# A change to a kernel

A Trainium2 kernel in Tile. Each change is traced through the code before it is run; then its result is given, and at the end why.

## The inputs

From the reference program:

~~~python
D_MODEL = 1024
BATCH = 1
SEQ = 512
DEPTH = 2
A_HEADS = 4
A_DK = 128
A_DV = 128
A_KD = A_HEADS * A_DK
A_WIDTH = A_HEADS * A_DV
A_CHUNK = 64
B_Q_HEADS = 8
B_KV_HEADS = 2
B_HEAD_DIM = 64
B_WIDTH = B_Q_HEADS * B_HEAD_DIM
B_KV_WIDTH = B_KV_HEADS * B_HEAD_DIM
WINDOW = 128
ROPE_DIM = B_HEAD_DIM // 4
ROPE_THETA = 500000.0
AB_IN_WIDTH = 2 * A_KD + 2 * A_WIDTH + B_WIDTH + 2 * B_KV_WIDTH
AB_OUT_WIDTH = A_WIDTH + B_WIDTH
POOL_WINDOWS = (2, 4, 8, 16)
POOL_GROUPS = 4
POOL_GROUP = D_MODEL // POOL_GROUPS
D_FF = 2816
CONV_WIDTH = 3
N_EVEN = (DEPTH + 1) // 2
N_ODD = DEPTH // 2
ALPHA = (2.0 * DEPTH) ** 0.25
BETA = (8.0 * DEPTH) ** -0.25
LN_EPS = 1e-5
RMS_EPS = 1e-6
F32 = jnp.float32
CTX_LEN = 256
GRID_W = 64
N_EVEN_2 = (DEPTH + 1) // 2
N_ODD_2 = DEPTH // 2
N_MOD = 6
EPS = 1e-6
MIX_WIDTH = D_MODEL
FOURIER_WIDTH = MIX_WIDTH // 2
FOURIER_GROUPS = 4
FOURIER_GROUP_DIM = FOURIER_WIDTH // FOURIER_GROUPS
GLA_HEADS = 4
GLA_DV = GLA_VAL_WIDTH // GLA_HEADS
def setup_inputs(seed=0):
    out = dict(first_inputs(seed))
    for name, value in second_inputs(seed + 1).items():
        if name != "x":
            out[name + "_2"] = value
    return out
def setup_inputs(seed=0):
    import zlib
    import numpy as np
    out = dict(_drawn_inputs(seed))
    spreads = {}
    factors = {'hgrn_norm_g': 8.0,
     'attn_sinks': 8.0,
     'pool_scale': 8.0,
     'ffn_conv_b': 8.0,
     'g_norm_mix_2': 3.739,
     'g_norm_ffn_2': 3.175,
     'g_norm_final_2': 2.723,
     'g_gla_out_2': 7.183,
     'g_q_2': 8.0,
     'g_k_2': 8.0,
     'b_ffn_conv_2': 3.739}
    for name, (base, spread) in spreads.items():
        noise = np.random.default_rng([zlib.crc32(name.encode()), seed]).standard_normal(out[name].shape)
        drawn = base * np.exp(spread * noise) if base else spread * noise
        out[name] = __import__('jax').numpy.asarray(drawn.astype(out[name].dtype))
    for name, factor in factors.items():
        out[name] = (out[name] * factor).astype(out[name].dtype)
    return out
~~~

## The kernel

This version passes the check below. Parts that the changes do not touch are left out, as marked.

~~~python
# ... lines 1 to 4 stand in the diff
import concourse.tile as tile
from concourse import mybir
F32 = mybir.dt.float32
F32R = mybir.dt.float32r
I32 = mybir.dt.int32
U8 = mybir.dt.uint8
AF = mybir.ActivationFunctionType
ALU = mybir.AluOpType
PSUM = bass.MemoryType.PSUM
P = 128
D = 1024
KD = 8
T = 512
TC = 256
# ... lines 19 to 21 left out
LN_EPS = 1e-5
EPS = 1e-6
# ... lines 24 to 36 left out
def constants():
# ... lines 38 to 49 left out
    sw = np.zeros((P, 256), np.float32)
# ... lines 51 to 79 left out
    rs = np.ones((P, T), np.float32)
# ... lines 81 to 89 left out
def layout(inp):
# ... lines 91 to 127 left out
    a["g_q"] = vec_layout(g("g_q_2"))[:, 0].copy()
    a["g_k"] = vec_layout(g("g_k_2"))[:, 0].copy()
# ... lines 130 to 136 left out
    return {k: np.ascontiguousarray(v) for k, v in a.items()}
DEBUG = dict(h0a=(128,8,512),oa=(128,4,512),ob=(128,4,512),h0b=(128,8,512),h1b=(128,8,512))
# ... lines 139 to 145 stand in the diff
        self.nc = tc.nc
        self.A = A
        self.n = 0
    def nm(self, s):
        self.n += 1
        return f"{s}_{self.n}"
    def pool(self, es, name, bufs=1, **kw):
        return es.enter_context(self.tc.tile_pool(name=name, bufs=bufs, **kw))
    def t(self, pool, shape, tag, dt=F32, bufs=None):
# ... lines 155 to 161 stand in the diff
        lh, ll = l
        rh, rl = r
        self.mm(out, lh, rh, start, False)
        self.mm(out, lh, rl, False, False)
        self.mm(out, ll, rh, False, stop)
    def mark(self, s):
        MARKS.append((int(self.nc.get_next_instruction_name().split("-")[1]), s))
# ... lines 169 to 176 left out
    def load_mask(self, name, pool=None):
        r = self.raw(self.A[name].rearrange("p a b -> p (a b)"), 1024)
        t = self.t(pool or self.cp, [P, 8, P], "c_" + name, U8)
        self.nc.vector.tensor_copy(t.rearrange("p a b -> p (a b)"), r[:, :1024])
        return t
    def setup(self, es):
        nc = self.nc
        self.cp = self.pool(es, "cp")
        self.wp = self.pool(es, "wp")
        self.xp = self.pool(es, "xp")
# ... lines 187 to 201 stand in the diff
        for _ in range(n):
            while self.fillers:
                try:
                    next(self.fillers[0])
                    break
                except StopIteration:
                    self.fillers.pop(0)
    def drain(self):
        while self.fillers:
            self.tick()
    def raw(self, src, n=2048):
        t = self.t(self.wp, [P, 2048], "raw", bufs=NRAW)
# ... lines 214 to 221 left out
    def piece(self, src, nk=KD):
        r = self.raw(src, nk * 256)[:, :nk * 256].rearrange("p (k c) -> p k c", c=256)
        return lambda j: self.split2(r[:, :, j * P:(j + 1) * P], nk)
# ... lines 225 to 231 left out
    def mod_third(self, M, pad, w, bias, ncol, g):
        nc = self.nc
        acc = self.ps()
        for k in range(KD):
            r = self.raw(w[k * P:(k + 1) * P, g * 2048:(g + 1) * 2048])
            with self.tc.high_priority():
                for q in range(4):
                    self.mm(acc[32 * q:32 * q + 32, :], pad[:, k, :], r[:, q * 512:(q + 1) * 512],
                            k == 0, k == KD - 1, skip_group_check=True, tile_position=(0, 32 * q))
            if k < KD - 1:
                yield
        row = self.nt()
        nc.vector.tensor_copy(row, acc)
        tp = self.ps((P, 4, P))
        for b in range(4):
            nc.tensor.transpose(tp[:, b, :], row[:, b * P:(b + 1) * P], self.ident)
        for i in range(ncol):
            o = M[:, i, g * 16:(g + 1) * 16].rearrange("p (q b) -> p b q", b=4)
            nc.vector.tensor_tensor(out=o, in0=tp[:, :, i::32],
                                    in1=bias[:, g * 16:(g + 1) * 16].rearrange("p (q b) -> p b q", b=4), op=ALU.add)
# ... lines 252 to 320 stand in the diff
                nc.vector.scalar_tensor_tensor(out=t, in0=X[:, k, c0:c0 + n], scalar=A[:, k:k + 1], in1=rs,
                                               op0=ALU.mult, op1=ALU.mult)
            self.finish(oh[:, k, c0:c0 + n], ol[:, k, c0:c0 + n], t, B[:, k:k + 1])
    def finish(self, oh, ol, t, b):
        nc = self.nc
        nc.scalar.activation(oh, t, AF.Identity, bias=b)
        nc.vector.scalar_tensor_tensor(out=ol, in0=t, scalar=b, in1=oh.bitcast(F32), op0=ALU.add, op1=ALU.subtract)
    def split(self, oh, ol, src):
        self.nc.scalar.copy(oh, src)
# ... lines 330 to 335 stand in the diff
            nc.gpsimd.tensor_scalar(out=x, in0=x, scalar1=A[:, k:k + 1], scalar2=B[:, k:k + 1], op0=ALU.mult, op1=ALU.add)
    def hpair(self, n=T):
        return (self.t(self.xp, [P, KD, n], "hH", F32R), self.t(self.xp, [P, KD, n], "hL", F32R))
    def proj(self, ps, w, h, nk=KD):
        for k in range(nk):
            self.mm3(ps, [x[:, k, :] for x in w], [x(k) if callable(x) else x[:, k, :] for x in h], k == 0, k == nk - 1)
    def projT(self, w, h, c0=0, n=T, nk=KD):
        ps = self.ps((P, n))
        self.proj(ps, w, [x[:, :, c0:c0 + n] for x in h], nk)
        return ps
    def pieceK(self, src):
        r = self.raw(src)[:, :].rearrange("p (k c) -> p k c", c=256)
        return [self.split2(r[:, 4 * j:4 * j + 4, :], 4, 256) for j in range(2)]
    def projN(self, src, hs, put):
        ws = self.pieceK(src)
        n = len(hs)
        pss = [self.ps((P, 256)) for _ in range(n)]
        for j in range(2):
            for c in range(n):
                o = pss[c]
                for k in range(4):
                    l, r = [x[:, 4 * j + k, :] for x in hs[c]], [x[:, k, :] for x in ws[j]]
                    st, sp = j == 0 and k == 0, j == 1 and k == 3
                    self.mm3(o, l, r, st, sp)
        for i, ps in enumerate(pss):
            put(i, ps)
    def add_out(self, X, d, c0, n, ps, gv):
# ... lines 363 to 395 stand in the diff
        gmax = max(b - a for a, b in groups)
        with ExitStack() as es:
            gp = self.pool(es, self.nm("ffn"), reuse_waits="tile")
            def finish(f, g, f0, o, n, pu, pv):
                t = gate(gp, f, pu, pv, n)
                self.split(g[0][:, f - f0, o:o + n], g[1][:, f - f0, o:o + n], t)
            def up_group(f0, f1, first):
                g = (self.t(gp, [P, gmax, tot], "gH", F32R, bufs=2), self.t(gp, [P, gmax, tot], "gL", F32R, bufs=2))
                f = f0
                if first:
# ... lines 406 to 408 left out
                    for i in range(nf2):
                        pc = self.piece(up[f0 + i])
# ... lines 411 to 423 left out
                for f in range(f, f1):
                    pc = self.piece(up[f])
# ... lines 426 to 434 left out
            def down_group(f0, f1, g):
                nf = f1 - f0
                for c in range(4):
                    pc = self.piece(dn[c, :, f0:f1, :], nf)
# ... lines 439 to 447 left out
            def last_down(gs):
                f0, f1 = gs[0][0], gs[-1][1]
                nf = f1 - f0
                per = 8 // nf
                ws = []
                for c in range(4):
                    r = self.raw(dn[c, :, f0:f1, :], nf * 256)[:, :nf * 256].rearrange("p (k c) -> p k c", c=256)
                    ws.append(r)
                H = {}
                for d0 in range(0, KD, per):
                    h = self.t(self.wp, [P, 1024], "wh", F32R, bufs=NW)
                    l = self.t(self.wp, [P, 1024], "wl", F32R, bufs=NW)
                    for d in range(d0, d0 + per):
                        o = (d - d0) * nf * P
                        vw = [x[:, o:o + nf * P].rearrange("p (k c) -> p k c", c=P) for x in (h, l)]
                        r = ws[d // 2][:, :, (d % 2) * P:(d % 2 + 1) * P]
                        nc.scalar.copy(vw[0], r)
                        nc.vector.tensor_tensor(out=vw[1], in0=r, in1=vw[0].bitcast(F32), op=ALU.subtract)
                        H[d] = vw
                fs = [(g, f) for a, b, g in gs for f in range(b - a)]
                o = 0
# ... lines 469 to 482 stand in the diff
            for i, (f0, f1) in enumerate(groups):
                g = up_group(f0, f1, i == 0)
# ... lines 485 to 496 stand in the diff
                                               in1=t[:, sh:], op0=ALU.mult, op1=ALU.add)
            nc.scalar.activation(t, t, AF.Silu)
            nc.vector.tensor_tensor(out=t, in0=t, in1=pv, op=ALU.mult)
            return t
        return gate
    def gate2(self, l):
        nc = self.nc
        cw, cb = self.cw2, self.cb2
        def conv(t, ps, f, n):
            nc.scalar.activation(t, ps, AF.Identity, scale=cw[:, l, 1, f:f + 1], bias=cb[:, l, f:f + 1])
            nc.vector.scalar_tensor_tensor(out=t[:, 1:], in0=ps[:, :n - 1], scalar=cw[:, l, 0, f:f + 1],
                                           in1=t[:, 1:], op0=ALU.mult, op1=ALU.add)
# ... lines 509 to 516 stand in the diff
            nc.vector.tensor_tensor(out=t, in0=t, in1=u, op=ALU.mult)
            return t
        return gate
    def head_out(self, dst, o, g, sil, n):
# ... lines 521 to 532 stand in the diff
    def rope_tables(self, C, S):
        nc = self.nc
        pi = self.t(self.np, [P, T], "nt", I32, bufs=NT)
        nc.sync.dma_start(pi, self.A["pos"].rearrange("(o t) -> o t", o=1).broadcast_to([P, T]))
        a, k = self.nt(), self.nt()
# ... lines 538 to 541 left out
        nc.vector.tensor_scalar(out=k, in0=k, scalar1=magic, scalar2=None, op0=ALU.add)
        nc.vector.tensor_scalar(out=k, in0=k, scalar1=-magic, scalar2=None, op0=ALU.add)
# ... lines 544 to 551 left out
        nc.scalar.activation(C, a, AF.Sin, scale=0.5)
# ... lines 553 to 567 left out
    def even1(self, h, X, gv, kind, st):
        nc = self.nc
        A = self.A
        win = A["w_in"]
        sl = lambda j: slice(j * T, (j + 1) * T)
        with ExitStack() as es:
            self.mark("hgrnP")
            ep = self.pool(es, "hgrn", reuse_waits="tile")
# ... lines 576 to 585 left out
            def gates(pr):
# ... lines 587 to 589 left out
                pc = self.piece(win[2 + pr])
                for j in range(2):
# ... lines 592 to 595 left out
                    nc.scalar.activation(k, ps, AF.Sigmoid, scale=-1.0)
                    nc.vector.tensor_scalar(out=f, in0=f, scalar1=om[:, hd:hd + 1], scalar2=lb[:, hd:hd + 1],
                                            op0=ALU.mult, op1=ALU.add)
                    nc.vector.tensor_scalar(out=k, in0=k, scalar1=om[:, hd:hd + 1], scalar2=None, op0=ALU.mult)
                pc = self.piece(win[pr])
                for j in range(2):
                    nc.scalar.copy(q[pr][:, sl(j)], self.projT(pc(j), h))
                self.tick(2)
            gates(0)
            for j in range(2):
                self.projN(win[4 + j], [[x[:, :, c * P:(c + 1) * P] for x in h] for c in range(4)],
# ... lines 607 to 613 stand in the diff
                    nc.scalar.activation(sag[:, pr * 2 + j, :], self.projT(pc(j), h), AF.Silu)
                self.tick()
# ... lines 616 to 628 stand in the diff
            cat = lambda k: [x[:, k % 4, :] for x in (catA, catB)[k // 4]]
            yield from self.outproj(A["w_out"], cat, X, gv, T, kind, st)
    def hgrn_head(self, cp, hd, PI, kk, q, v, sil, dst):
        nc = self.nc
        n = T
        att = self.t(cp, [P, 4, P], "att")
        SE = self.t(cp, [P, n], "SE")
        Qs = [self.t(cp, [P, n], f"lvQ{i}") for i in range(2)]
        Ks = [self.t(cp, [P, n], f"lvK{i}") for i in range(2)]
# ... lines 638 to 674 left out
        for c in range(3):
            sp = self.ps((P, P))
            self.mm(sp, kn[:, c, :], vs(c), True, True)
            S = self.t(cp, [P, P], f"S{c}")
# ... lines 679 to 690 left out
    def swa_inputs(self, h, es):
        nc = self.nc
        win = self.A["w_in"]
        self.mark("swaP")
        sp = self.pool(es, "swa", reuse_waits="tile")
        C, S = self.t(sp, [P, T], "C"), self.t(sp, [P, T], "S")
        self.rope_tables(C, S)
        qr = self.t(sp, [P, 4, T], "qr")
        kr = self.t(sp, [P, T], "kr")
        kp = [[self.t(sp, [P, T], f"kp{a}{b}") for b in range(2)] for a in range(2)]
        vd = self.t(sp, [P, 4, 2, 2, 64], "vd")
        def rope(dst, ps):
            x = self.nt()
            nc.scalar.copy(x, ps)
            rot = self.ps()
            self.mm(rot, self.perm, x, True, True)
            y = self.nt()
            nc.vector.tensor_tensor(out=y, in0=S, in1=rot, op=ALU.mult)
            nc.gpsimd.tensor_tensor(out=x, in0=x, in1=C, op=ALU.mult)
            nc.vector.tensor_tensor(out=dst, in0=x, in1=y, op=ALU.add)
        pc = self.piece(win[10])
        rope(kr, self.projT(pc(0), h))
        vT = self.nt()
        nc.scalar.copy(vT, self.projT(pc(1), h))
        for a in range(2):
            for b in range(2):
                nc.gpsimd.memset(kp[a][b][64 * (1 - b):64 * (1 - b) + 64, :], 0.0)
                nc.scalar.copy(kp[a][b][64 * b:64 * b + 64, :], kr[64 * a:64 * a + 64, :])
        vt = self.ps((P, 4, P))
        for c in range(4):
            nc.tensor.transpose(vt[:, c, :], vT[:, c * P:(c + 1) * P], self.ident)
        for b in range(2):
            nc.scalar.copy(vd[:, :, :, b, :], vt.rearrange("p c (k d) -> p c k d", k=2))
        for j2 in range(2):
            pc = self.piece(win[8 + j2])
            for j in range(2):
                rope(qr[:, j2 * 2 + j, :], self.projT(pc(j), h))
            self.tick(2)
        return sp, qr, kp, vd
    def swa(self, sw, catB, es):
        nc = self.nc
        sp, qr, kp, vd = sw
        for blk in range(4):
            lo = 0 if blk else P
            nk = 2 if blk else 1
            nm = self.t(sp, [P, 8], "nm", bufs=2)
# ... lines 737 to 774 left out
    def first_block(self, X):
        nc = self.nc
        A = self.A
# ... lines 778 to 782 left out
        self.ident = self.t(self.cp0, [P, P], "ident")
        nc.sync.dma_start(self.ident, A["k_ident"])
        self.mark("mod0")
        for _ in third(0, 0):
# ... lines 787 to 807 left out
        self.apply(h, X, 0, T, A0, m(0, 0), None)
        for k in range(KD):
# ... lines 810 to 812 left out
        st = {}
        vec = None
        for c0 in self.even1(h, X, m(0, 2), "ln", st):
            if c0 == 0:
                self.drain()
                self.mark("ln0a")
# ... lines 819 to 825 stand in the diff
        self.fillers += [third(1, 0), third(1, 1), third(1, 2)]
# ... lines 827 to 843 stand in the diff
            raw = self.raw(A["pool_w"].rearrange("p a b c -> p (a b c)")).rearrange("p (g k c) -> p g k c", g=4, k=2)
            W = [self.split2(raw[:, 2 * i:2 * i + 2].rearrange("p g k c -> p (g k) c"), 4, 256) for i in range(2)]
            for i, c0 in enumerate((0, 256)):
                for k in range(KD):
# ... lines 848 to 850 left out
                    nc.vector.scalar_tensor_tensor(out=x, in0=X[:, k, c0:c0 + 256], scalar=a[:, k:k + 1], in1=rss[i],
                                                   op0=ALU.mult, op1=ALU.mult)
                    nc.scalar.activation(x, x, AF.Identity, bias=b[:, k:k + 1])
# ... lines 854 to 856 left out
                    eng = nc.gpsimd if g == 3 else nc.vector
# ... lines 858 to 866 left out
                    nc.vector.scalar_tensor_tensor(out=cur, in0=cur, scalar=1.0 / w, in1=x, op0=ALU.mult, op1=ALU.subtract)
                    self.split(cat[0][:, k, c0:c0 + 256], cat[1][:, k, c0:c0 + 256], cur)
                self.ln_residual(X, c0, 256, ga, ba, rss[i])
                for d in range(KD):
                    g, j = d // 2, d % 2
                    ps = self.ps((P, 256))
                    for k in range(2):
# ... lines 874 to 880 stand in the diff
                self.ln_mid(h, X, c0, vec, st)
        self.dump("h1b", h[0].bitcast(F32))
        self.mark("ffn1_1")
# ... lines 884 to 899 stand in the diff
        A = self.A
        nch = n // P
        win = A["w_ei"]
        with ExitStack() as es:
            self.mark(f"e2P{n}")
            gp = self.pool(es, self.nm("even2"), reuse_waits="tile")
            zr = self.t(gp, [P, KD, 16], "zr")
            nc.sync.dma_start(zr, A["w_ez"])
            zH = self.t(self.wp, [P, 1024], "wh", F32R, bufs=NW).rearrange("p (k c) -> p k c", c=P)
            zL = self.t(self.wp, [P, 1024], "wl", F32R, bufs=NW).rearrange("p (k c) -> p k c", c=P)
# ... lines 910 to 919 left out
            pc = self.piece(win[2])
            for j in range(2):
                nc.scalar.mul(q[:, j, :], self.projT(pc(j), h, 0, n), 0.125)
            pc = self.piece(win[3])
# ... lines 924 to 930 left out
            for p2 in range(2):
                pc = self.piece(win[p2])
# ... lines 933 to 942 left out
            for pr in range(2):
                pc = self.piece(win[6 + pr])
# ... lines 945 to 947 left out
            cat = [self.cat_tile("hL", n), self.cat_tile("hH", n)]
# ... lines 949 to 973 left out
    def gla_pair(self, es0, pr, q, k_, v, zT, sr, cat, n, states, last):
        nc = self.nc
        nch = n // P
        tt = nc.vector.tensor_tensor
        ch = lambda x: x.rearrange("p (c t) -> p c t", t=P)
        with ExitStack() as es:
            gp = self.pool(es, self.nm("gla"), reuse_waits="tile")
# ... lines 981 to 1001 left out
            cs, cb = cum
# ... lines 1003 to 1047 left out
            for d in range(2):
# ... lines 1049 to 1065 left out
                S = None if states is None else states[pr][d]
                Sl = {}
                order = range(nch) if d == 0 else range(nch - 1, -1, -1)
                for i, c in enumerate(order):
# ... lines 1070 to 1078 left out
                    for hh in range(2):
                        s_ = slice(64 * hh, 64 * hh + 64)
                        src = ps[s_, hh * P:(hh + 1) * P]
# ... lines 1082 to 1086 left out
                    S = S2
                Ss.append(Sl)
                fin.append(S)
            for hh in range(2):
                hd = pr * 2 + hh
                op = self.ps((P, nch, P))
                for c in range(nch):
                    terms = [(v[:, c, hd * P:(hd + 1) * P], att[:, c, hh, :])]
                    for d in range(2):
                        if Ss[d][c] is not None:
                            terms.append((Ss[d][c], Qp[d][:, hh, c * P:(c + 1) * P]))
                    for i, (l_, r_) in enumerate(terms):
                        self.mm(op[:, c, :], l_, r_, i == 0, i == len(terms) - 1)
                self.head_out((cat[0][:, hd, :], cat[1][:, hd, :]), op.rearrange("p c t -> p (c t)"),
                              self.g_gla[:, hd:hd + 1], sr[:, hd, :], n)
        return fin
    def qk(self, dst, ps, g, n, C=None, S=None):
# ... lines 1104 to 1117 stand in the diff
        nc.vector.tensor_tensor(out=dst, in0=x, in1=y, op=ALU.add)
    def attention(self, h, hc, X, gv, st):
        nc = self.nc
        A = self.A
        wq = A["w_qkv"]
        NK = TC + T
        with ExitStack() as es:
            self.mark("attnP")
            ap = self.pool(es, "attn", reuse_waits="tile")
# ... lines 1127 to 1134 stand in the diff
            for j in range(2):
                w = pc(j)
                self.qk(kT[:, j, TC:], self.projT(w, h), self.g_k, T, C, S)
                self.qk(kT[:, j, :TC], self.projT(w, hc, 0, TC), self.g_k, TC)
            hs = [[x[:, :, c * P:(c + 1) * P] for x in hc] for c in range(2)] + \
                [[x[:, :, c * P:(c + 1) * P] for x in h] for c in range(4)]
            self.projN(wq[5], hs, lambda c, ps: nc.scalar.copy(v[:, c, :], ps))
            for p2 in range(4):
                pc = self.piece(wq[p2])
                for j in range(2):
                    self.qk(q[:, p2 * 2 + j, :], self.projT(pc(j), h), self.g_q, T, C, S)
# ... lines 1146 to 1152 stand in the diff
                Ps = self.t(sp, [P, 4, NK], "P", bufs=2)
                mx = self.t(sp, [P, 4, 2], "mx", bufs=2)
                sm = self.t(sp, [P, 4, 2], "sm", bufs=2)
                for b in range(4):
                    pss = []
                    for i in range(2):
                        ps = self.ps((P, 384))
                        self.mm(ps, q[:, hd, b * P:(b + 1) * P], kT[:, g, i * 384:(i + 1) * 384], True, True)
                        nc.vector.reduce_max(mx[:, b, i:i + 1], ps, axis=mybir.AxisListType.X)
                        pss.append(ps)
                    nc.vector.tensor_tensor(out=mx[:, b, 0:1], in0=mx[:, b, 0:1], in1=mx[:, b, 1:2], op=ALU.max)
                    nc.vector.tensor_scalar(out=mx[:, b, 0:1], in0=mx[:, b, 0:1], scalar1=-sc, scalar2=None, op0=ALU.mult)
                    for i in range(2):
                        nc.scalar.activation(Ps[:, b, i * 384:(i + 1) * 384], pss[i], AF.Exp, scale=sc,
                                             bias=mx[:, b, 0:1], accum_out=sm[:, b, i:i + 1])
                    nc.vector.tensor_tensor(out=sm[:, b, 0:1], in0=sm[:, b, 0:1], in1=sm[:, b, 1:2], op=ALU.add)
# ... lines 1169 to 1172 left out
                for kb in range(6):
                    tp = self.ps((P, 4, P))
                    for b in range(4):
                        nc.tensor.transpose(tp[:, b, :], Ps[:, b, kb * P:(kb + 1) * P], self.ident)
                    pt = self.nt()
                    nc.scalar.copy(pt, tp.rearrange("p b q -> p (b q)"))
# ... lines 1179 to 1184 stand in the diff
        nc = self.nc
        A = self.A
        for n in ("k_fd", "k_reset", "cw2", "cb2", "g_mix", "g_ffn", "g_fin", "b_gate", "g_gla", "g_q", "g_k"):
            setattr(self, n.removeprefix("k_"), self.load(n))
        self.bmask = self.load_mask("k_bmask")
        self.wgate = self.t(self.cp, [P, 2, 256], "wgate")
# ... lines 1191 to 1194 left out
        self.M2 = [self.t(self.cp, [P, 2, 48], f"M2_{l}") for l in range(2)]
        self.Xc = self.t(self.cp, [P, KD, TC], "Xc")
        nc.sync.dma_start(self.Xc, A["ctxT"])
        return lambda l, g: self.mod_third(self.M2[l], pad, A["mod2"][l], m2b[:, l], 2, g)
    def second_block(self, X):
        nc = self.nc
        A = self.A
        self.drain()
        M = self.M2
        Xc = self.Xc
        m = lambda l, c, i: M[l][:, c, i * KD:(i + 1) * KD]
        def av(g, l, c, i):
            o = self.v("A2")
            nc.vector.scalar_tensor_tensor(out=o, in0=m(l, c, i), scalar=1.0, in1=g, op0=ALU.add, op1=ALU.mult)
# ... lines 1209 to 1223 stand in the diff
        for c0, _ in self.even2(h, X, m(0, 0, 2), T, states, True, "rms", st):
            if c0 == 0:
                self.mark("n21")
                h = self.hpair()
            self.rms(h, X, c0, ax, m(0, 0, 3), st)
# ... lines 1229 to 1235 stand in the diff
            self.mark("ffn2_0")
            h2 = hc2 = None
            for Xs, c0 in self.ffn(A["up2_0"], A["dn2_0"], [(h, X, m(0, 0, 5), T), (hc, Xc, m(0, 1, 5), TC)], gr,
                                   self.gate2(0), "rms", st):
                if Xs is X:
                    if h2 is None:
                        self.drain()
                        ax = av(self.g_mix[:, 1], 1, 0, 1)
                        ac = av(self.g_mix[:, 1], 1, 1, 1)
                        h2 = self.hpair()
                    self.rms(h2, X, c0, ax, m(1, 0, 0), st[id(X)])
                else:
                    hc2 = (self.t(p, [P, KD, TC], "hcH", F32R), self.t(p, [P, KD, TC], "hcL", F32R))
                    self.rms(hc2, Xc, 0, ac, m(1, 1, 0), st[id(Xc)])
            st = {}
            ax = av(self.g_ffn[:, 1], 1, 0, 4)
            first = True
            for c0 in self.attention(h2, hc2, X, m(1, 0, 2), st):
                if first:
                    self.mark("n22")
                    h = self.hpair()
                    first = False
# ... lines 1258 to 1267 stand in the diff
                                               op0=ALU.mult, op1=ALU.mult)
            nc.sync.dma_start(A["out"][:, :, c0:c0 + 256], X[:, :, c0:c0 + 256])
            self.mark("ffn2_1")
def body(nc, tc, A):
    with ExitStack() as es:
        k = K(tc, A)
        k.setup(es)
        X = k.t(k.xp, [P, KD, T], "X")
        k.cp0 = k.cp
        k.cp = k.pool(es, "cp1")
        k.es = es
# ... lines 1279 to 1284 left out
    A = {n: nc.dram_tensor(n, a.shape, mybir.dt.from_np(a.dtype), kind="ExternalInput").ap() for n, a in arrays.items()}
# ... lines 1286 to 1291 left out
~~~

## The check

Each version is built for the chip and then run in the instruction-level simulator with its race detector on. The run must end, and the outputs must be finite and agree with the reference within bounds. A version can fail by a data race, a semaphore race, a deadlock, NaN or inf, wrong values, a read of memory that it has not written, or a refusal by the build. The simulator fills memory that was never written with NaN and refuses most reads of bytes that still belong to an earlier tile. Tile gives a tile its slot at its first write; tiles of one tag take their slots in the order in which the code first writes them, while other ready work may be reordered; a deadlock over slots is found when the kernel is built.

## Change 1, to the kernel above

~~~diff
--- before.py
+++ after.py
@@ -1,4 +1,4 @@
-from contextlib import ExitStack
+from contextlib import ExitStack, contextmanager
 import numpy as np
 import concourse.bass as bass
 import concourse.bacc as bacc
@@ -139,7 +139,8 @@
 MARKS = []
 NRAW = 2
 NW = 4
-NT = 7
+NT = 5
+NPS = dict(ps=6, ss=2)
 class K:
     def __init__(self, tc, A):
         self.tc = tc
@@ -155,7 +156,7 @@
         kw = {} if bufs is None else {"bufs": bufs}
         return pool.tile(shape, dt, tag=tag, name=self.nm(tag), **kw)
     def ps(self, shape=(P, 512), tag="ps"):
-        return self.psum.tile(list(shape), F32, tag=tag, bufs=dict(ps=6, ss=2)[tag], name=self.nm(tag))
+        return self.psum.tile(list(shape), F32, tag=tag, bufs=NPS[tag], name=self.nm(tag))
     def mm(self, out, l, r, start, stop, **kw):
         self.nc.tensor.matmul(out, l, r, start=start, stop=stop, **kw)
     def mm3(self, out, l, r, start, stop):
@@ -187,15 +188,12 @@
         self.np = self.pool(es, "np")
         self.psum = self.pool(es, "psum", 1, space=PSUM)
         self.fillers = []
-        self.ones = self.t(self.cp, [P, P], "ones")
-        nc.vector.memset(self.ones, 1.0 / D)
-        self.ones128 = self.t(self.cp, [P, P], "ones128")
-        nc.vector.memset(self.ones128, 1.0 / P)
-        self.eps = {}
-        for v in (LN_EPS, EPS):
-            e = self.t(self.cp, [P, 1], "eps%g" % v)
-            nc.vector.memset(e, v)
-            self.eps[v] = e
+        self.bn = None
+        for name, w, v in (("ones", P, 1.0), ("ones768", P, 1.0 / 768), ("colD", 1, 1.0 / D), ("col128", 1, 1.0 / P),
+                           ("mhalf", 4, -0.5)):
+            t = self.t(self.cp, [P, w], name)
+            nc.vector.memset(t, v)
+            setattr(self, name, t)
     def nt(self, n=512):
         return self.t(self.np, [P, 512], "nt", bufs=NT)[:, :n]
     def tick(self, n=1):
@@ -252,69 +250,101 @@
         yield
     def v(self, tag, n=KD):
         return self.t(self.cp, [P, n], self.nm("v" + tag))
-    def rstd(self, ms, eps, n):
-        nc = self.nc
-        a = self.nt(n)
-        y = self.nt(n)
-        nc.scalar.activation(a, ms, AF.Ln, bias=self.eps[eps])
-        nc.scalar.activation(y, a, AF.Exp, scale=-0.5)
-        nc.scalar.activation(a, y, AF.Square)
-        nc.vector.scalar_tensor_tensor(out=a, in0=ms, scalar=eps, in1=a, op0=ALU.add, op1=ALU.mult)
-        nc.vector.tensor_scalar(out=a, in0=a, scalar1=-0.5, scalar2=1.5, op0=ALU.mult, op1=ALU.add)
-        nc.vector.tensor_tensor(out=y, in0=y, in1=a, op=ALU.mult)
-        return y
-    def stat(self, st, kind, X, d, c0, n):
-        nc = self.nc
-        x = X[:, d, c0:c0 + n]
-        if kind == "rms":
-            q = self.nt(n)
-            nc.scalar.activation(q, x, AF.Square)
-            x = q
-        key = c0
-        if key not in st:
-            st[key] = [x, None]
-        elif st[key][1] is None:
-            s = self.nt(n)
-            nc.gpsimd.tensor_tensor(out=s, in0=st[key][0], in1=x, op=ALU.add)
-            st[key][1] = s
+    def spread(self, col, nch):
+        nc = self.nc
+        dg = self.t(self.np, [P, 4, P], "dg", bufs=2)[:, :nch, :]
+        nc.vector.tensor_tensor(out=dg, in0=self.ident.rearrange("p (o q) -> p o q", o=1).to_broadcast([P, nch, P]),
+                                in1=col.rearrange("p (c o) -> p c o", o=1).to_broadcast([P, nch, P]), op=ALU.mult)
+        b = self.ps((P, nch * P), "ss")
+        self.mm(b, self.ones, dg.rearrange("p c q -> p (c q)"), True, True)
+        return b
+    def power(self, col, nch):
+        r = self.t(self.np, [P, 4], "rc", bufs=2)[:, :nch]
+        self.nc.gpsimd.tensor_tensor(out=r, in0=col, in1=self.mhalf[:, :nch], op=ALU.pow)
+        return r
+    def token_sums(self, terms, scale):
+        n = terms[0][0].shape[-1]
+        o = self.ps((P, len(terms), n // P), "ss")
+        for i, ts in enumerate(terms):
+            for c in range(n // P):
+                for j, t in enumerate(ts):
+                    self.mm(o[:, i, c:c + 1], t[:, c * P:(c + 1) * P], scale, j == 0, j == len(ts) - 1)
+        return o
+    def feat_rstd(self, sq, n):
+        nch = n // P
+        o = self.token_sums([[sq]], self.col128)
+        c = self.t(self.np, [P, 4], "cc", bufs=2)[:, :nch]
+        self.nc.vector.tensor_scalar(out=c, in0=o[:, 0], scalar1=EPS, scalar2=None, op0=ALU.add)
+        return self.spread(self.power(c, nch), nch)
+    @contextmanager
+    def norm_pool(self):
+        with self.tc.tile_pool(name=self.nm("bn"), bufs=1, reuse_waits="tile") as p:
+            old, self.bn = self.bn, p
+            yield
+            self.bn = old
+    def norm(self, kind, X, c0, n=256):
+        return dict(kind=kind, X=X, c0=c0, n=n, s=None, q=[None, None], one=[None, None])
+    def square_sum(self, st, d):
+        nc = self.nc
+        q = self.t(self.bn, [P, 256], "sq", bufs=4)
+        nc.scalar.activation(q, st["X"][:, d, st["c0"]:st["c0"] + st["n"]], AF.Square)
+        i = d % 2
+        if st["q"][i] is None:
+            st["q"][i] = self.t(self.bn, [P, 256], "s2", bufs=4)
+            st["one"][i] = q
         else:
-            s = st[key][1]
-            nc.gpsimd.tensor_tensor(out=s, in0=s, in1=x, op=ALU.add)
-    def stats(self, kind, X, c0, n, st=None):
-        nc = self.nc
-        if st is None:
-            st = {}
-            for d in range(KD):
-                self.stat(st, kind, X, d, c0, n)
-        m = self.ps((P, n), "ss")
-        self.mm(m, self.ones, st[c0][1], True, True)
-        if kind == "rms":
-            return self.rstd(m, EPS, n)
-        acc = [None, None]
-        prev = [None, None]
+            in0 = st["q"][i] if st["one"][i] is None else st["one"][i]
+            (nc.vector if i == 0 else nc.gpsimd).tensor_tensor(out=st["q"][i], in0=in0, in1=q, op=ALU.add)
+            st["one"][i] = None
+    def norm_add(self, st, d):
+        nc = self.nc
+        X, c0, n = st["X"], st["c0"], st["n"]
+        x = lambda k: X[:, k, c0:c0 + n]
+        if st["kind"] == "rms":
+            self.square_sum(st, d)
+            return
+        if d == 1:
+            st["s"] = self.t(self.bn, [P, 256], "s1", bufs=2)
+            nc.gpsimd.tensor_tensor(out=st["s"], in0=x(0), in1=x(1), op=ALU.add)
+        elif d > 1:
+            if d > 5:
+                nc.vector.tensor_tensor(out=x(d), in0=x(d), in1=st["m"], op=ALU.subtract)
+            nc.gpsimd.tensor_tensor(out=st["s"], in0=st["s"], in1=x(d), op=ALU.add)
+        if d == 5:
+            m = st["m"] = self.ps((P, n), "ss")
+            self.mm(m, self.ones768, st["s"], True, True)
+            for k in range(6):
+                nc.vector.tensor_tensor(out=x(k), in0=x(k), in1=m, op=ALU.subtract)
+                self.square_sum(st, k)
+            nc.vector.scalar_tensor_tensor(out=st["s"], in0=m, scalar=-6.0, in1=st["s"], op0=ALU.mult, op1=ALU.add)
+        if d > 5:
+            self.square_sum(st, d)
+    def norm_end(self, st):
+        nc = self.nc
+        X, c0, n = st["X"], st["c0"], st["n"]
+        nch = n // P
+        cc = self.t(self.np, [P, 4], "cc", bufs=2)
+        if st["kind"] == "rms":
+            o = self.token_sums([st["q"]], self.colD)
+            c = cc[:, :nch]
+            nc.vector.tensor_scalar(out=c, in0=o[:, 0], scalar1=EPS, scalar2=None, op0=ALU.add)
+            return self.spread(self.power(c, nch), nch)
+        o = self.token_sums([[st["s"]], st["q"]], self.colD)
+        m, c = cc[:, :nch], cc[:, 2:2 + nch]
+        nc.vector.tensor_copy(m, o[:, 0])
+        mb = self.spread(m, nch)
+        nc.vector.tensor_tensor(out=c, in0=m, in1=m, op=ALU.mult)
+        nc.vector.scalar_tensor_tensor(out=c, in0=o[:, 1], scalar=LN_EPS, in1=c, op0=ALU.add, op1=ALU.subtract)
+        rb = self.spread(self.power(c, nch), nch)
         for k in range(KD):
             x = X[:, k, c0:c0 + n]
-            nc.vector.tensor_tensor(out=x, in0=x, in1=m, op=ALU.subtract)
-            q = self.nt(n)
-            nc.scalar.activation(q, x, AF.Square)
-            i = 0 if k < 5 else 1
-            eng = nc.vector if i == 0 else nc.gpsimd
-            if prev[i] is None:
-                prev[i] = q
-            elif acc[i] is None:
-                acc[i] = q
-                eng.tensor_tensor(out=q, in0=prev[i], in1=q, op=ALU.add)
-            else:
-                eng.tensor_tensor(out=acc[i], in0=acc[i], in1=q, op=ALU.add)
-        ms = self.ps((P, n), "ss")
-        self.mm(ms, self.ones, acc[0], True, False)
-        self.mm(ms, self.ones, acc[1], False, True)
-        return self.rstd(ms, LN_EPS, n)
+            nc.vector.tensor_tensor(out=x, in0=x, in1=mb, op=ALU.subtract)
+        return rb
     def apply(self, out, X, c0, n, A, B, rs):
         nc = self.nc
         oh, ol = out
         for k in range(KD):
-            t = self.nt(n)
+            t = self.nt(n) if rs is None else self.t(self.bn, [P, 256], "ap", bufs=3)[:, :n]
             if rs is None:
                 nc.vector.tensor_scalar(out=t, in0=X[:, k, c0:c0 + n], scalar1=A[:, k:k + 1], scalar2=None, op0=ALU.mult)
             else:
@@ -330,6 +360,9 @@
         self.nc.vector.tensor_tensor(out=ol, in0=src, in1=oh.bitcast(F32), op=ALU.subtract)
     def ln_residual(self, X, c0, n, A, B, rs):
         nc = self.nc
+        rc = self.t(self.bn, [P, 256], "rs", bufs=2)[:, :n]
+        nc.scalar.copy(rc, rs)
+        rs = rc
         for k in range(KD):
             x = X[:, k, c0:c0 + n]
             nc.gpsimd.tensor_tensor(out=x, in0=x, in1=rs, op=ALU.mult)
@@ -363,33 +396,34 @@
         x = X[:, d, c0:c0 + n]
         self.nc.vector.scalar_tensor_tensor(out=x, in0=ps, scalar=gv[:, d:d + 1], in1=x, op0=ALU.mult, op1=ALU.add)
     def outproj(self, src, cat, X, gv, n, kind, st):
-        nh = n // 2 if n == T else n
-        todo = []
-        for cb in range(4):
-            pc = self.piece(src[cb])
-            for j in range(2):
-                d = cb * 2 + j
-                w = pc(j)
-                if d < 6:
-                    ps = self.ps((P, n))
+        with self.norm_pool():
+            nh = 256
+            todo = []
+            for c0 in range(0, n, nh):
+                st[c0] = self.norm(kind, X, c0)
+            for cb in range(4):
+                pc = self.piece(src[cb])
+                for j in range(2):
+                    d = cb * 2 + j
+                    w = pc(j)
+                    if d < 6:
+                        ps = self.ps((P, n))
+                        for k in range(KD):
+                            self.mm3(ps, [x[:, k, :] for x in w], cat(k), k == 0, k == KD - 1)
+                        self.add_out(X, d, 0, n, ps, gv)
+                        for c0 in range(0, n, nh):
+                            self.norm_add(st[c0], d)
+                    else:
+                        todo.append((d, w))
+                    self.tick()
+            for c0 in range(0, n, nh):
+                for d, w in todo:
+                    ps = self.ps((P, nh))
                     for k in range(KD):
-                        self.mm3(ps, [x[:, k, :] for x in w], cat(k), k == 0, k == KD - 1)
-                    self.add_out(X, d, 0, n, ps, gv)
-                    if kind:
-                        for c0 in range(0, n, nh):
-                            self.stat(st, kind, X, d, c0, nh)
-                else:
-                    todo.append((d, w))
-                self.tick()
-        for c0 in range(0, n, nh):
-            for d, w in todo:
-                ps = self.ps((P, nh))
-                for k in range(KD):
-                    self.mm3(ps, [x[:, k, :] for x in w], [x[:, c0:c0 + nh] for x in cat(k)], k == 0, k == KD - 1)
-                self.add_out(X, d, c0, nh, ps, gv)
-                if kind:
-                    self.stat(st, kind, X, d, c0, nh)
-            yield c0
+                        self.mm3(ps, [x[:, k, :] for x in w], [x[:, c0:c0 + nh] for x in cat(k)], k == 0, k == KD - 1)
+                    self.add_out(X, d, c0, nh, ps, gv)
+                    self.norm_add(st[c0], d)
+                yield c0
     def ffn(self, up, dn, segs, groups, gate, kind, st, nticks=1, nlast=1):
         nc = self.nc
         tot = sum(s[3] for s in segs)
@@ -469,14 +503,14 @@
                 for h, X, gv, n in segs:
                     nh = min(n, 256)
                     for c0 in range(0, n, nh):
+                        st[id(X)][c0] = self.norm(kind, X, c0)
                         for d in range(KD):
                             ps = self.ps((P, nh))
                             for i, (g, f) in enumerate(fs):
                                 self.mm3(ps, [x[:, i, :] for x in H[d]], [x[:, f, o + c0:o + c0 + nh] for x in g],
                                          i == 0, i == nf - 1)
                             self.add_out(X, d, c0, nh, ps, gv)
-                            if kind:
-                                self.stat(st[id(X)], kind, X, d, c0, nh)
+                            self.norm_add(st[id(X)][c0], d)
                         yield X, c0
                     o += n
             prev = []
@@ -485,12 +519,13 @@
                 if prev and i < len(groups) - nlast + 1:
                     down_group(*prev.pop())
                 prev.append((f0, f1, g))
-            yield from last_down(prev)
+            with self.norm_pool():
+                yield from last_down(prev)
     def gate1(self, l):
         nc = self.nc
         cw, cb = self.cw1, self.cb1
         def gate(gp, f, pu, pv, n):
-            t = self.t(gp, [P, n], f"t{n}", bufs=2)
+            t = self.t(gp, [P, T], "t", bufs=2)[:, :n]
             nc.scalar.activation(t, pu, AF.Identity, scale=cw[:, l, 2, f:f + 1], bias=cb[:, l, f:f + 1])
             for j, sh in ((1, 1), (0, 2)):
                 nc.vector.scalar_tensor_tensor(out=t[:, sh:], in0=pu[:, :n - sh], scalar=cw[:, l, j, f:f + 1],
@@ -509,8 +544,8 @@
             nc.vector.scalar_tensor_tensor(out=t[:, :n - 1], in0=ps[:, 1:], scalar=cw[:, l, 2, f:f + 1],
                                            in1=t[:, :n - 1], op0=ALU.mult, op1=ALU.add)
         def gate(gp, f, pg, pv, n):
-            t = self.t(gp, [P, n], f"t{n}", bufs=2)
-            u = self.t(gp, [P, n], f"u{n}", bufs=2)
+            t = self.t(gp, [P, T], "t", bufs=2)[:, :n]
+            u = self.t(gp, [P, T], "u", bufs=2)[:, :n]
             conv(t, pg, f, n)
             nc.scalar.activation(t, t, AF.Silu)
             conv(u, pv, NF + f, n)
@@ -521,12 +556,11 @@
         nc = self.nc
         sq = self.nt(n)
         nc.scalar.activation(sq, o, AF.Square)
-        ms = self.ps((P, n))
-        self.mm(ms, self.ones128, sq, True, True)
-        rs = self.rstd(ms, EPS, n)
-        nc.vector.scalar_tensor_tensor(out=rs, in0=o, scalar=g, in1=rs, op0=ALU.mult, op1=ALU.mult)
-        nc.vector.tensor_tensor(out=rs, in0=rs, in1=sil, op=ALU.mult)
-        self.split(dst[0], dst[1], rs)
+        rs = self.feat_rstd(sq, n)
+        y = self.nt(n)
+        nc.vector.scalar_tensor_tensor(out=y, in0=sil, scalar=g, in1=rs, op0=ALU.mult, op1=ALU.mult)
+        nc.vector.tensor_tensor(out=y, in0=y, in1=o, op=ALU.mult)
+        self.split(dst[0], dst[1], y)
     def cat_tile(self, tag, n):
         t = self.t(self.xp, [P, 2, 4, n], tag, F32R)
         return t[:, 0], t[:, 1]
@@ -607,7 +641,8 @@
                            lambda c, ps: nc.scalar.copy(v[:, c, j * 256:(j + 1) * 256], ps))
                 self.tick()
             gates(1)
-            sw = self.swa_inputs(h, es)
+            es2 = es.enter_context(ExitStack())
+            sw = self.swa_inputs(h, es2)
             for pr in range(2):
                 pc = self.piece(win[6 + pr])
                 for j in range(2):
@@ -616,13 +651,14 @@
             self.mark("hgrnC")
             catA = self.cat_tile("hH", T)
             catB = self.cat_tile("hL", T)
-            cp = self.pool(es, "hgrnc", reuse_waits="tile")
+            cp = self.pool(es2, "hgrnc", reuse_waits="tile")
             for hd in range(4):
                 self.hgrn_head(cp, hd, PI[hd // 2][:, sl(hd % 2)], kk[hd // 2][:, sl(hd % 2)], q[hd // 2][:, sl(hd % 2)], v,
                                sag[:, hd, :], (catA[0][:, hd, :], catA[1][:, hd, :]))
                 self.tick(2)
             self.mark("swaC")
             self.swa(sw, catB, es)
+            es2.close()
             self.dump("oa", catA[0].bitcast(F32))
             self.dump("ob", catB[0].bitcast(F32))
             self.mark("out1")
@@ -819,7 +855,7 @@
                 vec = scaled(0, 0, m(0, 4), m(0, 3))
                 h = self.hpair()
             self.ln_mid(h, X, c0, vec, st)
-        groups = [(0, 3), (3, 6), (6, 9), (9, 12), (12, 15), (15, 18), (18, 20), (20, 22)]
+        groups = [(0, 6), (6, 12), (12, 18), (18, 22)]
         self.dump("h0b", h[0].bitcast(F32))
         self.cp = self.pool(self.es, "cp2", reuse_waits="tile")
         third2 = self.second_setup()
@@ -827,17 +863,18 @@
         st = {id(X): {}}
         self.mark("ffn1_0")
         rss = []
-        for _, c0 in self.ffn(A["up1_0"], A["dn1_0"], [(h, X, m(0, 5), T)], groups, self.gate1(0), "ln", st, nlast=2):
+        for _, c0 in self.ffn(A["up1_0"], A["dn1_0"], [(h, X, m(0, 5), T)], groups, self.gate1(0), "ln", st):
             if c0 == 0:
                 self.drain()
-            rss.append(self.stats("ln", X, c0, 256, st[id(X)]))
+            rss.append(self.norm_end(st[id(X)][c0]))
         self.mark("pool")
         a, b, ga, ba = scaled(0, 1, m(1, 1), m(1, 0))
         gsc = self.v("gs")
         nc.vector.tensor_tensor(out=gsc, in0=m(1, 2), in1=self.pool_s, op=ALU.mult)
         vec = scaled(1, 0, m(1, 4), m(1, 3))
-        st = {}
+        st = {c0: self.norm("ln", X, c0) for c0 in (0, 256)}
         with ExitStack() as es:
+            es.enter_context(self.norm_pool())
             tp = self.pool(es, "pm", reuse_waits="tile")
             hh = self.t(tp, [P, KD, T], "ph")
             cat = (self.t(tp, [P, KD, T], "pcH", F32R), self.t(tp, [P, KD, T], "pcL", F32R))
@@ -874,7 +911,7 @@
                         self.mm3(ps, [x[:, 2 * (g % 2) + k, j * P:(j + 1) * P] for x in W[g // 2]],
                                  [x[:, 2 * g + k, c0:c0 + 256] for x in cat], k == 0, k == 1)
                     self.add_out(X, d, c0, 256, ps, gsc)
-                    self.stat(st, "ln", X, d, c0, 256)
+                    self.norm_add(st[c0], d)
             self.mark("ln1a")
             h = self.hpair()
             for c0 in (0, 256):
@@ -884,16 +921,20 @@
         st = {id(X): {}}
         self.fillers += [third2(0, i) for i in range(3)]
         self.third2 = third2
-        for _, c0 in self.ffn(A["up1_1"], A["dn1_1"], [(h, X, m(1, 5), T)], groups, self.gate1(1), "ln", st, nlast=2):
-            rs = self.stats("ln", X, c0, 256, st[id(X)])
+        for _, c0 in self.ffn(A["up1_1"], A["dn1_1"], [(h, X, m(1, 5), T)], groups, self.gate1(1), "ln", st):
+            rs = self.norm_end(st[id(X)][c0])
             self.ln_residual(X, c0, 256, self.ln_g[:, 1, 1], self.ln_b[:, 1, 1], rs)
     def ln_mid(self, h, X, c0, vec, st):
         a, b, ga, ba = vec
-        rs = self.stats("ln", X, c0, 256, st)
+        rs = self.norm_end(st[c0])
         self.apply(h, X, c0, 256, a, b, rs)
         self.ln_residual(X, c0, 256, ga, ba, rs)
     def rms(self, h, X, c0, A, B, st=None, n=256):
-        rs = self.stats("rms", X, c0, n, st)
+        if st is None:
+            st = {c0: self.norm("rms", X, c0)}
+            for d in range(KD):
+                self.norm_add(st[c0], d)
+        rs = self.norm_end(st[c0])
         self.apply(h, X, c0, n, A, B, rs)
     def even2(self, h, X, gv, n, states, last, kind, st):
         nc = self.nc
@@ -1104,14 +1145,14 @@
         nc = self.nc
         sq = self.nt(n)
         nc.scalar.activation(sq, ps, AF.Square)
-        ms = self.ps((P, n))
-        self.mm(ms, self.ones128, sq, True, True)
-        rs = self.rstd(ms, EPS, n)
+        x = self.nt(n)
+        nc.scalar.activation(x, ps, AF.Identity, scale=g)
+        rs = self.feat_rstd(sq, n)
         if C is None:
-            nc.vector.scalar_tensor_tensor(out=dst, in0=ps, scalar=g, in1=rs, op0=ALU.mult, op1=ALU.mult)
+            nc.vector.tensor_tensor(out=dst, in0=x, in1=rs, op=ALU.mult)
             return
-        x, y = rs, self.nt(n)
-        nc.vector.scalar_tensor_tensor(out=x, in0=ps, scalar=g, in1=rs, op0=ALU.mult, op1=ALU.mult)
+        y = self.nt(n)
+        nc.vector.tensor_tensor(out=x, in0=x, in1=rs, op=ALU.mult)
         nc.vector.tensor_tensor(out=y[0:64], in0=x[64:], in1=S[64:], op=ALU.mult)
         nc.vector.tensor_tensor(out=y[64:], in0=x[0:64], in1=S[0:64], op=ALU.mult)
         nc.gpsimd.tensor_tensor(out=x, in0=x, in1=C, op=ALU.mult)
@@ -1127,8 +1168,10 @@
             kT = self.t(ap, [P, 2, NK], "kT")
             v = self.t(ap, [P, 6, 256], "v")
             q = self.t(ap, [P, 8, T], "q")
-            C = self.t(ap, [P, T], "axC")
-            S = self.t(ap, [P, T], "axS")
+            es3 = es.enter_context(ExitStack())
+            rp = self.pool(es3, "attn_r", reuse_waits="tile")
+            C = self.t(rp, [P, T], "axC")
+            S = self.t(rp, [P, T], "axS")
             nc.sync.dma_start(C, A["k_axC"])
             nc.sync.dma_start(S, A["k_axS"])
             pc = self.piece(wq[4])
@@ -1146,7 +1189,9 @@
                 self.tick()
             cat = self.hpair()
             self.mark("attnC")
-            sp = self.pool(es, "attn_s", reuse_waits="tile")
+            es3.close()
+            es2 = es.enter_context(ExitStack())
+            sp = self.pool(es2, "attn_s", reuse_waits="tile")
             sc = float(P) ** -0.5
             for hd in range(8):
                 g = hd // 4
@@ -1179,6 +1224,7 @@
                     self.mm(op, v[:, kb, g * P:(g + 1) * P], pt, kb == 0, kb == 5)
                 self.split(cat[0][:, hd, :], cat[1][:, hd, :], op)
                 self.tick()
+            es2.close()
             self.mark("ao")
             yield from self.outproj(A["w_ao"], lambda k: [x[:, k, :] for x in cat], X, gv, T, "rms", st)
     def second_setup(self):
@@ -1209,15 +1255,19 @@
             return o
         self.mark("ctxn")
         hc = self.hpair(TC)
-        self.rms(hc, Xc, 0, av(self.g_mix[:, 0], 0, 1, 1), m(0, 1, 0))
+        with self.norm_pool():
+            self.rms(hc, Xc, 0, av(self.g_mix[:, 0], 0, 1, 1), m(0, 1, 0))
         stc = {}
         for c0, fin in self.even2(hc, Xc, m(0, 1, 2), TC, None, False, "rms", stc):
             states = fin
+            rsc = self.t(self.cp, [P, TC], "rsc")
+            nc.scalar.copy(rsc, self.norm_end(stc[0]))
         self.mark("n20")
         h = self.hpair()
         ax = av(self.g_mix[:, 0], 0, 0, 1)
-        for c0 in (0, 256):
-            self.rms(h, X, c0, ax, m(0, 0, 0))
+        with self.norm_pool():
+            for c0 in (0, 256):
+                self.rms(h, X, c0, ax, m(0, 0, 0))
         st = {}
         ax = av(self.g_ffn[:, 0], 0, 0, 4)
         ac = av(self.g_ffn[:, 0], 0, 1, 4)
@@ -1229,7 +1279,8 @@
         with ExitStack() as es:
             p = self.pool(es, "hcf", reuse_waits="tile")
             hc = (self.t(p, [P, KD, TC], "hcH", F32R), self.t(p, [P, KD, TC], "hcL", F32R))
-            self.rms(hc, Xc, 0, ac, m(0, 1, 3), stc)
+            with self.norm_pool():
+                self.apply(hc, Xc, 0, TC, ac, m(0, 1, 3), rsc)
             gr = [(0, 2), (2, 4)] + [(i, i + 3) for i in range(4, 22, 3)]
             st = {id(X): {}, id(Xc): {}}
             self.fillers += [self.third2(1, i) for i in range(3)]
@@ -1258,10 +1309,10 @@
                 self.rms(h, X, c0, ax, m(1, 0, 3), st)
         st = {id(X): {}}
         self.mark("ffn2_1")
-        for _, c0 in self.ffn(A["up2_1"], A["dn2_1"], [(h, X, m(1, 0, 5), T)], [(0, 3), (3, 6), (6, 9), (9, 12), (12, 15), (15, 18), (18, 20), (20, 22)],
-                              self.gate2(1), "rms", st, nlast=2):
+        for _, c0 in self.ffn(A["up2_1"], A["dn2_1"], [(h, X, m(1, 0, 5), T)], [(0, 6), (6, 12), (12, 18), (18, 22)],
+                              self.gate2(1), "rms", st):
             self.mark("nf")
-            rs = self.stats("rms", X, c0, 256, st[id(X)])
+            rs = self.norm_end(st[id(X)][c0])
             for k in range(KD):
                 x = X[:, k, c0:c0 + 256]
                 nc.vector.scalar_tensor_tensor(out=x, in0=x, scalar=self.g_fin[:, k:k + 1], in1=rs,
~~~

### Trace

1. The diff, in order.
- Constants: NT goes 7 to 5, and NPS keeps ps=6, ss=2.
- `setup`: the eps tiles go. `ones768`, `colD`, `col128` and `mhalf` arrive.
- Statistics: `rstd`, `stat` and `stats` become `spread`, `power`, `token_sums`, `feat_rstd`, `norm_pool`, `norm`, `square_sum`, `norm_add` and `norm_end`. New tags are dg, rc, cc (np pool) and sq=4, s2=4, s1=2, ap=3, rs=2 (bn pool). The returned factor now lies in an ss bank.
- `apply` takes "ap". `ln_residual` copies rs into SBUF first.
- `outproj` and `last_down` create one norm record per 256-column half and run inside a norm pool.
- Gates: the tags t and u are shared over segment sizes.
- `head_out` and `qk`: use `feat_rstd`.
- `even1` and `attention`: inner pools close early.
- Groups become 6, 6, 6, 4 with nlast=1.
- `second_block`: `rsc` is kept for the context.

2. New constants. `ones`, `ones768`, `colD`, `col128` and `mhalf` are memset on VectorE in `setup`, before any use, and `setattr` supplies the names. `ident` is written by DMA in `first_block` before `self.mark("mod0")`, ahead of the first `spread`. `self.eps` has no remaining printed reader.

3. Operand legality. Does any VectorE instruction take two PSUM tensors? `apply`: in0 is X in SBUF, in1 is rs in PSUM. `norm_end`: in0=`o[:, 1]` in PSUM, in1=c in SBUF. `head_out`: sil with rs, then y with o. `qk`: x was first copied to SBUF by the activation. One PSUM input each. GpSimd: `power` reads col and mhalf, both SBUF, and `ln_residual` reads the copy made by `nc.scalar.copy(rc, rs)`. No GpSimd instruction in the printed new code touches PSUM. The Trainium skill does not say whether GpSimd offers `ALU.pow`.

4. `token_sums` puts several groups in one bank, each a separate column, with start on j==0. By the Trainium skill's PSUM page a start clears the written bits of the whole bank on the quadrants it writes, but not its data, so only groups open at once would suffer. Here each column's group ends before the next begins, and TensorE matmuls complete in program order. Values stand.

5. Arithmetic of the LN. At d=5, m is the sum of x0..x5 over 768, subtracted from k=0..5. The record s becomes s-6m, and x6, x7 are shifted by m before being added. The sum is then that of the shifted x, `norm_end` takes its mean through 1/D, and the variance is E[x²]-mean²+eps. This is shift invariant.

6. ss banks in `outproj`, LN kind. At d=5 both halves take an m: slots A and B. After c0=0's d=7, A is free. `norm_end` writes o into A. mb needs a slot while B still holds the other half's m. o's readers are the copy and the `scalar_tensor_tensor`, and neither depends on mb, so A frees. rb needs mb's readers, eight subtractions that do not depend on rb; A frees again. rb then waits on `apply`, whose h needs the hH tile of cat released. That needs c0=256's matmuls, which take ps slots and no ss. No cycle.

7. `rss` after ffn1_0: half 0's rb holds A, while half 1's m, o, mb and rb follow one another in B. In the pool stage `ln_residual(..., rss[0])` frees A before the first m of c0=0; the second frees B before the m of c0=256.

8. sq slots, LN kind. At d=5 squares k=0..5 run for one half: sq0 and sq1 are stored in `one`, sq2 combines with sq0, sq3 with sq1. Four are live at most, then sq4 reuses sq0. The other half follows only after these. s2 takes two tiles per half, so 4 for two halves, matching bufs=4. Four suffice here.

9. sq slots, rms kind. `norm_add` goes directly to `self.square_sum(st, d)` for every d. `attention` ends with `self.outproj(A["w_ao"], ..., T, "rms", st)`, so n=512 and `range(0, 512, 256)` gives two records. The loop for d<6 calls `for c0 in range(0, n, nh): self.norm_add(st[c0], d)`. By hand:
- d=0, c0=0: sq0 goes to st[0].one[0].
- d=0, c0=256: sq1 goes to st[256].one[0].
- d=1, c0=0: sq2 goes to st[0].one[1].
- d=1, c0=256: sq3 goes to st[256].one[1].
- d=2, c0=0: the activation must first-write sq4.

All four slots are taken. Who frees sq0? Only `tensor_tensor(out=st["q"][i], in0=in0, in1=q)` with in0=sq0 and in1=sq4. sq1 waits for sq5, sq2 for sq6, sq3 for sq7, and each of these comes after sq4 in the tag's order. So sq4 waits for a slot, and every slot's last reader waits for sq4 or a later sq.

10. Can reordering rescue it? Tiles of one tag are first written in code order, so sq5 cannot go ahead, and it would need a slot as well. The s2 tiles (4) do not help, since `one` holds q itself rather than a copy. No other reader of sq exists. `norm_pool` opens afresh around `outproj`, bufs=4 is fixed in the tile call, and nothing closes the cycle. The loop is static, so every schedule meets it.

11. Where first? `even2` on X is also called with T and "rms". Its call into `outproj` is in left-out lines, so it may meet the cycle earlier. The context pass has n=256: one record, at most four sq live, which works. `rms` with st None and `last_down` handle one record at a time.

12. Groups: raw needs 6*256=1536 of 2048 elements and the split pieces 6*128=768 of 1024. The last group has nf=4, per=2, so four wh tiles against NW=4. `prev` holds one group. Indices fit.

13. Space. For ffn1, xp is 48 KiB, wp 48, np about 14, g tiles 4*12=48, t 4, bn at most 12: at most about 174 KiB of roughly 208, before the constants. ffn2_0 has xp 48, wp 48, np 14, g 36, hcf 16, t and u 8, bn 11: about 181. The constant pools are partly left out, so the total cannot be formed. A space refusal stays possible. `es2.close()` in `even1` depends on whether `swa` opens a pool on es, in left-out lines.

14. Forecast: the rms `outproj` over 512 columns holds four first squares in four sq slots and requires a fifth to release any. That is certain on every schedule and should be found at build as a slot deadlock. A refusal for space or for the GpSimd power operation is only possible, and ranks behind it.

Verdict before the run: it deadlocks (chance of passing: 4 in 100).

### Result

The version deadlocked.

~~~text
DeadlockException: Deadlock detected!
Tile sq_2041_12115 (needed by I-12116, InstActivation from kernel.py::290) is waiting for a slot of tag 'sq' of pool 'bn_2021' (bufs=4); all of that tag's slots are held by sq_2026_12041, sq_2028_12044, sq_2033_12077, sq_2035_12080.
Tile wh_2143_12867 (needed by I-12869, InstTensorCopy from kernel.py::217) is waiting for a slot of tag 'wh' of pool 'wp' (bufs=4); all of that tag's slots are held by wh_2115_12501, wh_2117_12505, wh_2122_12513, wh_2124_12517.
Tile raw_2157_13006 (needed by I-13007, InstDMACopy from kernel.py::212) is waiting for a slot of tag 'raw' of pool 'wp' (bufs=2); all of that tag's slots are held by raw_2142_12865, raw_2156_13000.
If the tiles on a line above must be live at the same time, raise bufs= for their tag or give some of them another tag.
  line 1338, in kernel: with tile.TileContext(nc, schedule_with_timeline_sim=True) as tc:
~~~

## Trying a fix

Step 9 found this. In bn_2021, sq_2026, sq_2028, sq_2033 and sq_2035 are the four squares parked in `one`, and sq_2041 is the fifth. The wh and raw lines are likely its backlog. First squares must leave sq; s2 already reserves four tiles for both halves.

~~~diff
--- before.py
+++ after.py
@@ -284,17 +284,15 @@
             self.bn = old
     def norm(self, kind, X, c0, n=256):
-        return dict(kind=kind, X=X, c0=c0, n=n, s=None, q=[None, None], one=[None, None])
+        return dict(kind=kind, X=X, c0=c0, n=n, s=None, q=[None, None])
     def square_sum(self, st, d):
         nc = self.nc
-        q = self.t(self.bn, [P, 256], "sq", bufs=4)
+        i = d % 2
+        first = st["q"][i] is None
+        q = self.t(self.bn, [P, 256], "s2" if first else "sq", bufs=4)
         nc.scalar.activation(q, st["X"][:, d, st["c0"]:st["c0"] + st["n"]], AF.Square)
-        i = d % 2
-        if st["q"][i] is None:
-            st["q"][i] = self.t(self.bn, [P, 256], "s2", bufs=4)
-            st["one"][i] = q
+        if first:
+            st["q"][i] = q
         else:
-            in0 = st["q"][i] if st["one"][i] is None else st["one"][i]
-            (nc.vector if i == 0 else nc.gpsimd).tensor_tensor(out=st["q"][i], in0=in0, in1=q, op=ALU.add)
-            st["one"][i] = None
+            (nc.vector if i == 0 else nc.gpsimd).tensor_tensor(out=st["q"][i], in0=st["q"][i], in1=q, op=ALU.add)
     def norm_add(self, st, d):
         nc = self.nc
~~~

The first square of each parity becomes the accumulator in s2: two halves times two parities fill exactly four slots. Every sq tile is then read by one addition and released, so none waits for a later square. The sums and their order stay the same, and no space is added. The s2 tiles are written earlier but released at the same `token_sums` reads. The hidden risk is a space total or slot fault in the later attention and ffn2 stages. Chance of passing: 79 in 100.

The patched version passed the check.

The run confirms that the slot cycle is gone, that the later stages build and fit, and that values and races pass; the patched version was not run on a chip. The patch cures the fault for the check. It gives up no part of the change and adds no space: each `s2` tile is only taken one square earlier, and the first addition now works in place. The code shows no other place that parks an `sq` tile.

## Why change 1 failed

The rule comes from the statement of the check: a tile needs its slot at its first write, and tiles of one tag are first written in code order. A tile whose last reader also reads a later tile of the same tag therefore keeps its slot until that later tile has a slot of its own. Before the change, `stat` kept a single chain per half, so the two halves parked only two squares among the seven slots of `nt`.

On a chip. The build stops while the instructions are being ordered, so no program exists and nothing reaches a chip.

The trace in hindsight. The forecast was right, and steps 9 and 10 decided it. Step 11 rested on left-out lines of `even2` for where the cycle is met first. The message gives the pool `bn_2021`, and the numbers of the `wh` tiles it names place that pool in `even2` on X, which comes before `attention`. Step 13's space doubt is settled for the check: the patched version keeps every tag size and buffer count of the failing one, and it fits. The doubt over GpSimd `ALU.pow` is settled for the check too, since the patched version keeps that line. Step 8's LN count holds: pairing within one half frees slots before the other half begins.

To carry over. When a change parks a rotating-tag tile until a later tile of the same tag arrives, count the most tiles that are parked at once over all interleaved records, here two halves times two parities, and give the tag at least one slot more than that count, or park the tiles under another tag that has a slot for each.
